# A change to a kernel

A Trainium2 kernel in Tile. Each change is traced through the code before it is run; then its result is given, and at the end why.

## The inputs

From the reference program:

~~~python
D_MODEL = 1024
BATCH = 1
SEQ = 256
DEPTH = 2
HEAD_DIM = 64
N_HEADS_DIL = D_MODEL // 128
N_HEADS_FOX = D_MODEL // 128
BRANCH_W = N_HEADS_DIL * HEAD_DIM
D_SSM = BRANCH_W
SSM_GROUP = 16
N_SSM_GROUPS = D_SSM // SSM_GROUP
SSM_STATE = 64
DT_MIN = 1e-3
DT_MAX = 1e-1
DIL_PATTERNS = ((128, 1), (512, 4), (2048, 16))
ROPE_THETA = 500000.0
ROPE_DIM = HEAD_DIM // 4
Q_BLOCK = 128
N_MEM = 256
N_HEADS_X = 4
HEAD_DIM_X = D_MODEL // N_HEADS_X
D_FF = 2816
N_EXPERTS = 8
TOP_K = 2
D_FF_EXPERT = 1408
N_DENSE = (DEPTH + 1) // 2
N_MOE = DEPTH // 2
N_BRANCH = 3
DEEPNORM_ALPHA = (2 * DEPTH) ** 0.25
DEEPNORM_BETA = (8 * DEPTH) ** -0.25
LN_EPS = 1e-5
IN_SPLITS = (D_SSM, 3 * BRANCH_W, 3 * BRANCH_W, N_HEADS_FOX, N_BRANCH * D_MODEL)
N_IN = sum(IN_SPLITS)
kernel_name = "hybrid_s5_dilated_fox_moe_deepnorm"
F32 = jnp.float32
~~~

The reference program's inputs, by name, type and shape:

~~~text
x: float32 [1, 256, 1024]
mem: float32 [1, 256, 1024]
positions: int32 [1, 256]
w_in: float32 [2, 1024, 6664]
b_forget: float32 [2, 8]
ssm_lambda_re: float32 [2, 32, 64]
ssm_lambda_im: float32 [2, 32, 64]
ssm_log_dt: float32 [2, 32]
ssm_b_re: float32 [2, 32, 64, 16]
ssm_b_im: float32 [2, 32, 64, 16]
ssm_c_re: float32 [2, 32, 16, 64]
ssm_c_im: float32 [2, 32, 16, 64]
ssm_d: float32 [2, 512]
w_glu: float32 [2, 512, 512]
w_branch: float32 [2, 3, 512, 1024]
w_mix_out: float32 [2, 1024, 1024]
ln_mix_g: float32 [2, 1024]
ln_mix_b: float32 [2, 1024]
w_xq: float32 [2, 1024, 1024]
w_xk: float32 [2, 1024, 1024]
w_xv: float32 [2, 1024, 1024]
w_xo: float32 [2, 1024, 1024]
ln_x_g: float32 [2, 1024]
ln_x_b: float32 [2, 1024]
ffn_w_gate: float32 [1, 1024, 2816]
ffn_w_up: float32 [1, 1024, 2816]
ffn_w_down: float32 [1, 2816, 1024]
moe_w_router: float32 [1, 1024, 8]
moe_b_router: float32 [1, 8]
moe_w_gate: float32 [1, 8, 1024, 1408]
moe_w_up: float32 [1, 8, 1024, 1408]
moe_w_down: float32 [1, 8, 1408, 1024]
ln_ffn_g: float32 [2, 1024]
ln_ffn_b: float32 [2, 1024]
~~~

## The kernel

This version passes the check below. Parts that the changes do not touch are left out, as marked.

~~~python
import contextlib
import math
import concourse.bass as bass
import concourse.tile as tile
from concourse import mybir
from concourse.masks import make_identity
F32 = mybir.dt.float32
F32R = mybir.dt.float32r
I32 = mybir.dt.int32
U32 = mybir.dt.uint32
AF = mybir.ActivationFunctionType
ALU = mybir.AluOpType
AX = mybir.AxisListType
PSUM = bass.MemoryType.PSUM
P = 128
D = 1024
KT = 8
S = 256
NT = 2
DEPTH = 2
HD = 64
NH = 8
BW = 512
NPIECE = 16
NHX = 4
DFF = 2816
NE = 8
DFE = 1408
ALPHA = (2 * DEPTH) ** 0.25
LN_EPS = 1e-5
ROPE_THETA = 500000.0
ROPE_HALF = 8
NEG = -1e30
GELU_C = math.sqrt(2.0 / math.pi)
MAGIC = 12582912.0
TWO_PI_HI = 6.28125
TWO_PI_MID = 0.0019350051879882812
TWO_PI_LO = 3.0199157628e-07
PI_SAFE = 3.1415925
OFF_U = 0
OFF_DIL = BW
OFF_FOX = BW + 3 * BW
OFF_F = BW + 6 * BW
OFF_G = OFF_F + NH
HALVES = (slice(0, 512), slice(512, 1024))
class Trunk:
    def __init__(self, tc, a, out):
        self.tc, self.nc, self.a, self.out = tc, tc.nc, a, out
        self.depth = 2
        self.plan, self.issued, self.pos, self.raw = [], 0, 0, {}
        self.sides, self.later = [], []
        self.ahead, self.ready = [], []
    def tick(self):
        for item in list(self.later):
            item[0] -= 1
            if item[0] <= 0:
                self.later.remove(item)
                item[1]()
        for side in list(self.sides):
            side[2] += side[1]
            while side[2] >= 1:
                side[2] -= 1
                if next(side[0], self) is self:
                    self.sides.remove(side)
                    break
    def after(self, units, fn):
        self.later.append([units, fn])
    def flush(self):
        while self.later:
            self.later.pop(0)[1]()
    def side(self, gen, rate):
        self.sides.append([gen, rate, 0.0])
        return gen
    def rate(self, gen, rate):
        for side in self.sides:
            if side[0] is gen:
                side[1] = rate
    def finish(self, gen):
        self.sides = [x for x in self.sides if x[0] is not gen]
        for _ in gen:
            pass
    def run(self):
        tc = self.tc
        with (
            tc.tile_pool(name="const", bufs=1) as self.const,
            tc.tile_pool(name="small", bufs=2) as self.small,
            tc.tile_pool(name="split", bufs=4) as self.splits,
            tc.tile_pool(name="slot", bufs=18) as self.slots,
            tc.tile_pool(name="mm", bufs=3, space=PSUM) as self.mm,
            tc.tile_pool(name="aux", bufs=5, space=PSUM) as self.aux,
        ):
            self.make_plan()
            self.ident = self.const.tile([P, P], F32, name="ident")
# ... lines 94 to 105 left out
    def slot(self, shape, dt=F32, name="slot"):
        return self.slots.tile(shape, dt, name=name, tag="slot")
    def bank(self, pool, name="bank"):
        return pool.tile([P, 512], F32, name=name, tag=pool.name)
    def work(self, shape, name, dt=F32):
        return self.small.tile(shape, dt, name=name, tag="work", bufs=8)
    def sm(self, shape, name, dt=F32, bufs=2):
        return self.small.tile(shape, dt, name=name, tag=name, bufs=bufs)
    def make_plan(self):
        a = self.a
        def ws(w, k, c0, c1):
            n = 2048 // k
            v = w.rearrange("(k p) n -> p k n", p=P)
            for c in range(c0, c1, n):
                self.plan.append((v[:, :, c:c + n], k, n))
        def xs(w, c0, c1, kt=KT):
            v = w.rearrange("(k p) n -> p k n", p=P)
            for c in range(c0, c1, 512):
                n = min(512, c1 - c)
                for k in range(0, kt, 4):
                    self.plan.append((v[:, k:k + 4, c:c + n], 4, n))
        def down(w, k):
            v = w.rearrange("(k p) n -> p k n", p=P)
            for i in range(0, k, 2):
                m = min(2, k - i)
                self.plan.append((v[:, i:i + m, :], m, D))
# ... lines 132 to 165 left out
    def load_raw(self, item):
        src, k, n = item
        t = self.slot([P, k, n], name="raw")
        self.nc.sync.dma_start(t, src)
        return t
    def prefetch(self, end):
        while self.issued < min(len(self.plan), end):
            self.raw[self.issued] = self.load_raw(self.plan[self.issued])
            self.issued += 1
    def next_raw(self):
        self.prefetch(self.pos + 1 + self.depth)
        self.pos += 1
        return self.raw.pop(self.pos - 1)
    def split(self, raw, keep=False):
        k, n = raw.shape[1], raw.shape[2]
        if keep:
            t = self.slot([P, 2, k, n], F32R, name="split")
        else:
            t = self.splits.tile([P, 2, k, n], F32R, name="split", tag="split")
        with self.queued():
            self.nc.scalar.copy(t[:, 0], raw)
            self.rest = self.nc.vector.tensor_sub(t[:, 1], raw, t[:, 0].bitcast(F32))
        return t[:, 0], t[:, 1]
    @contextlib.contextmanager
    def queued(self):
        with contextlib.ExitStack() as stack:
            for i in self.ahead:
                stack.enter_context(self.tc.issue_after(i.ins))
            yield
    @contextlib.contextmanager
    def in_order(self):
        cur = self.nc.cur_bb
        traced = cur.bb.instructions
        before = traced[-1]
        yield
        start = next(k for k in reversed(range(len(traced))) if traced[k] is before) + 1
        last = {}
        for i in traced[start:]:
            if i.engine in last:
                self.tc.add_manual_dep(i, last[i.engine], mybir.DependencyInfo(
                    mybir.DependencyClass.NoSync, mybir.DependencyReason.DATA), reason="in_order")
            last[i.engine] = i.name
    def parts(self, dst, ps, scale=1.0):
        first = self.nc.scalar.mul(dst[0], ps, scale)
        hi = dst[0].bitcast(F32)
        if scale == 1.0:
            self.nc.vector.tensor_sub(dst[1], ps, hi)
        else:
            self.nc.vector.scalar_tensor_tensor(dst[1], ps, scale, hi, op0=ALU.mult, op1=ALU.subtract)
        return first
    def mm3(self, ps, left, right, first, last):
        (lh, ll), (rh, rl) = left, right
        mm = self.nc.tensor.matmul
        mm(ps, lh, rh, start=first, stop=False)
        mm(ps, lh, rl, start=False, stop=False)
        mm(ps, ll, rh, start=False, stop=last)
    def gemm_ws(self, chunks, k, mov, evac):
        w = 1024 // k
        pair = 0
        for _ in range(chunks):
# ... lines 226 to 228 left out
            for c in range(0, n, w):
# ... lines 230 to 240 left out
                self.tick()
    def gemm_xs(self, groups, stat, evac, mid=None, kt=KT):
        for g in range(groups):
            ps, held = None, []
            for half in range(kt // 4):
                raw = self.next_raw()
                n = raw.shape[2]
                if ps is None:
                    ps = [self.bank(self.mm)[:, :n] for _ in range(NT)]
                def one(t, k, parts):
                    for j in range(2):
                        s = slice(t * P, t * P + P)
                        self.mm3(ps[t], (stat[0][:, k + j, s], stat[1][:, k + j, s]),
                                 (parts[0][:, j], parts[1][:, j]), k + j == 0, k + j == kt - 1)
# ... lines 255 to 271 left out
    def banks4(self, name):
        b = [self.bank(self.mm, name) for _ in range(3)] + [self.bank(self.aux, name)]
        return [b[0:2], b[2:4]]
    def gemm_down(self, k, stat, last=3):
        ps = self.banks4("down")
        def one(t, n, kk, parts):
            s = slice(n * 512, n * 512 + 512)
            self.mm3(ps[t][n], stat(kk, t), (parts[0][:, 0, s], parts[1][:, 0, s]), kk == 0, kk == k - 1)
# ... lines 280 to 298 left out
    def make_constants(self):
# ... lines 300 to 303 left out
        self.causal = c.tile([P, 384], F32, name="causal")
# ... lines 305 to 307 left out
        self.tri = c.tile([P, S], F32, name="tri")
        nc.gpsimd.memset(self.tri, 1.0)
        nc.gpsimd.affine_select(self.tri, self.tri, pattern=[[1, S]], compare_op=ALU.is_ge, fill=0.0,
                                base=0, channel_multiplier=-1)
        pi = c.tile([P, 2], I32, name="pi")
        nc.gpsimd.iota(pi[:, 0:1], pattern=[[1, 1]], base=0, channel_multiplier=1)
        pf = c.tile([P, 2], F32, name="pf")
        nc.vector.tensor_copy(pf[:, 0:1], pi[:, 0:1])
        self.fsel = fs = c.tile([32, 5], F32, name="fsel")
# ... lines 317 to 322 left out
        self.fwt = fw = c.tile([32, 6], F32, name="fwt")
# ... lines 324 to 327 left out
        self.fq = c.tile([P, S], F32, name="fq")
        self.fk = c.tile([P, S], F32R, name="fk")
        nc.gpsimd.memset(self.fq, 0.0)
        nc.gpsimd.memset(self.fk.bitcast(F32), 0.0)
        fi = c.tile([P, 2, 8], I32, name="fi")
        nc.gpsimd.iota(fi[:, 0], pattern=[[-1, 8]], base=16, channel_multiplier=1)
        nc.vector.tensor_single_scalar(fi[:, 1], fi[:, 0], 7, op=ALU.bitwise_and)
        self.fmask = c.tile([P, 8], F32, name="fmask")
        nc.vector.tensor_copy(self.fmask, fi[:, 1])
        nc.vector.tensor_scalar(self.fmask, self.fmask, 0.0, None, op0=ALU.is_equal)
        self.neghalf = c.tile([P, 1], F32, name="neghalf")
        nc.gpsimd.memset(self.neghalf, -0.5)
        self.bforget = c.tile([P, DEPTH, NH], F32, name="bforget")
        src = self.a["b_forget"]
        nc.sync.dma_start(self.bforget, bass.AP(tensor=src.tensor, offset=src.offset,
                                                ap=[[0, P], [1, DEPTH * NH]]))
# ... lines 344 to 346 left out
        self.gmask = c.tile([P, 4], F32, name="gmask")
# ... lines 348 to 350 left out
        self.hmask = c.tile([P, 2], F32, name="hmask")
        nc.vector.tensor_scalar(self.hmask[:, 0:1], pf[:, 0:1], 64.0, None, op0=ALU.is_lt)
        nc.vector.tensor_scalar(self.hmask[:, 1:2], pf[:, 0:1], 64.0, None, op0=ALU.is_ge)
        self.cb = c.tile([P, 4, P], F32, name="cb")
# ... lines 355 to 363 left out
        self.dilbias = c.tile([P, 384], F32, name="dilbias")
# ... lines 365 to 370 left out
    def sincos(self, ang, sin, cosm1, w):
        nc = self.nc
        nc.vector.tensor_scalar(w, ang, 1.0 / (2 * math.pi), MAGIC, op0=ALU.mult, op1=ALU.add)
        nc.vector.tensor_scalar_add(w, w, -MAGIC)
        for part in (TWO_PI_HI, TWO_PI_MID, TWO_PI_LO):
            nc.vector.scalar_tensor_tensor(ang, w, -part, ang, op0=ALU.mult, op1=ALU.add)
        nc.vector.tensor_scalar(ang, ang, PI_SAFE, -PI_SAFE, op0=ALU.min, op1=ALU.max)
        nc.scalar.activation(sin, ang, AF.Sin)
        nc.scalar.activation(w, ang, AF.Sin, scale=0.5)
        nc.vector.scalar_tensor_tensor(cosm1, w, -2.0, w, op0=ALU.mult, op1=ALU.mult)
    def rope_tables(self):
        import numpy as np
        nc, c = self.nc, self.const
        pos = c.tile([P, NT], I32, name="pos")
        nc.sync.dma_start(pos, self.a["positions"].rearrange("o (t p) -> p (o t)", p=P),
                          allow_slow_non_contiguous=True)
        posf = c.tile([P, NT], F32, name="posf")
        nc.vector.tensor_copy(posf, pos)
        inv = np.float32(ROPE_THETA) ** (-np.arange(0, 16, 2, dtype=np.float32) / np.float32(16))
        freq = c.tile([P, ROPE_HALF], F32, name="freq")
        for j in range(ROPE_HALF):
            nc.gpsimd.memset(freq[:, j:j + 1], float(inv[j]))
        ang = c.tile([P, NT, ROPE_HALF], F32, name="ang")
        for t in range(NT):
            nc.vector.tensor_scalar_mul(ang[:, t], freq, posf[:, t:t + 1])
        self.rcos = c.tile([P, NT, ROPE_HALF], F32, name="rcos")
        self.rsin = c.tile([P, NT, ROPE_HALF], F32, name="rsin")
        w = c.tile([P, NT, ROPE_HALF], F32, name="rw")
        self.sincos(ang, self.rsin, self.rcos, w)
        nc.vector.tensor_scalar_add(self.rcos, self.rcos, 1.0)
    def to_features(self, src, t, dst):
        for h in range(2):
            self.half_features(src, t, h, dst)
    def half_features(self, src, t, h, dst, scale=1.0):
        self.parts([m[:, 4 * h:4 * h + 4, t * P:t * P + P] for m in dst], self.turned(src, h), scale)
    def turned(self, src, h):
        ps = self.bank(self.aux, "tp").rearrange("p (a b) -> p a b", a=4)
        for i in range(4):
            k = 4 * h + i
            self.nc.tensor.transpose(ps[:, i], src[:, k * P:(k + 1) * P], self.ident)
        return ps
    def x_features(self, t):
        if t == 0:
            self.xt = self.new_features("xt")
        self.to_features(self.x[:, t], t, self.xt)
    def new_features(self, name):
        return (self.slot([P, KT, S], F32R, name=name + "h"), self.slot([P, KT, S], F32R, name=name + "l"))
    def load_x(self):
        self.x = self.slot([P, NT, D], name="x")
        src = self.a["x"].rearrange("o (t p) d -> p (o t) d", p=P)
        for t in range(NT):
            for h in range(2):
                s = slice(h * 512, h * 512 + 512)
                self.nc.sync.dma_start(self.x[:, t, s], src[:, t, s])
            self.prefetch(t + 1)
    def load_gb(self, g, b):
        gb = self.slot([P, 2, D], name="gb")
        for i, src in enumerate((g, b)):
            self.nc.sync.dma_start(gb[:, i], bass.AP(tensor=src.tensor, offset=src.offset,
                                                     ap=[[0, P], [1, D]]))
        return gb
    def residual(self, ps, t, n):
        x = self.x[:, t, HALVES[n]]
        self.nc.vector.scalar_tensor_tensor(x, x, ALPHA, ps[n], op0=ALU.mult, op1=ALU.add)
    def statistics(self, src):
        st = self.sm([P, 2, 6], "lnst")
        for n in range(2):
            self.nc.vector.bn_stats(st[:, n], src[n])
        return self.aggregate(st)
    def aggregate(self, st):
        nc = self.nc
        mv = self.sm([P, 2], "lnmv")
        nc.vector.bn_aggr(mv, st.rearrange("p a b -> p (a b)"))
        rs = self.sm([P, 2], "lnrs")
        nc.vector.tensor_scalar_add(rs[:, 0:1], mv[:, 1:2], LN_EPS)
        nc.gpsimd.tensor_tensor(rs[:, 1:2], rs[:, 0:1], self.neghalf, op=ALU.pow)
        return mv[:, 0:1], rs[:, 1:2]
    def scale_shift(self, dst, src, mean, rstd, gb, s):
        nc = self.nc
        nc.vector.scalar_tensor_tensor(dst, src, mean, gb[:, 0, s], op0=ALU.subtract, op1=ALU.mult)
        nc.vector.scalar_tensor_tensor(dst, dst, rstd, gb[:, 1, s], op0=ALU.mult, op1=ALU.add)
    def normalize(self, t, gb):
        x = [self.x[:, t, s] for s in HALVES]
        mean, rstd = self.statistics(x)
        for n, s in enumerate(HALVES):
            self.scale_shift(x[n], x[n], mean, rstd, gb, s)
    def add_norm(self, ps, gb, t):
        for n in range(2):
            self.residual(ps[t], t, n)
        self.normalize(t, gb)
    def ssm_params(self):
# ... lines 462 to 473 left out
        ps = self.bank(self.aux, "lam")
# ... lines 475 to 479 left out
        self.dskip = c.tile([P, DEPTH * 4], F32, name="dskip")
        nc.vector.tensor_copy(self.dskip, ps[:, 3 * n:3 * n + 8])
        lre, lim, dt, are, ang, sn, cm, w, th, e1, e2, den, t1, t2, nr, ni = (lam[:, j] for j in range(16))
# ... lines 483 to 494 left out
        nc.vector.tensor_tensor(small, t1, are, op=ALU.is_equal)
# ... lines 496 to 509 left out
        self.quo = c.tile([P, 2, n], F32, name="quo")
# ... lines 511 to 518 left out
        self.lam = c.tile([P, 2, n], F32, name="lam")
        self.ph2 = c.tile([P, 2, n], F32, name="ph2")
        self.rad2 = c.tile([P, n], F32, name="rad2")
# ... lines 522 to 524 left out
        yield
    def double_angle(self, dst, ph):
        nc = self.nc
        q = self.sm(list(ph.shape), f"dbl{ph.shape[2]}")
        nc.vector.tensor_add(q[:, 0], ph[:, 0], ph[:, 1])
        nc.vector.tensor_sub(q[:, 1], ph[:, 0], ph[:, 1])
        nc.vector.tensor_mul(dst[:, 0], q[:, 0], q[:, 1])
        nc.vector.scalar_tensor_tensor(dst[:, 1], ph[:, 0], 2.0, ph[:, 1], op0=ALU.mult, op1=ALU.mult)
    def complex_mul(self, dst, src, p, w, conj=False):
        nc = self.nc
        a, b = src.shape[2], src.shape[3]
        ws = []
        for j in range(2):
            x = w[:, j, :2 * a * b].rearrange("p (j a b) -> p j a b", j=2, b=b)
            nc.vector.tensor_mul(x, src, p[:, j][:, None, :, None].to_broadcast([P, 2, a, b]))
            ws.append(x)
        sub, add = (ALU.add, ALU.subtract) if conj else (ALU.subtract, ALU.add)
        nc.vector.tensor_tensor(dst[:, 0], ws[0][:, 0], ws[1][:, 1], op=sub)
        nc.vector.tensor_tensor(dst[:, 1], ws[0][:, 1], ws[1][:, 0], op=add)
# ... lines 544 to 588 left out
        ps = self.bank(self.aux, "cb")
# ... lines 590 to 624 left out
        def output(k, s):
            py = self.bank(self.aux, "ssmy").rearrange("p (m c) -> p m c", c=P)
            rows = [slice(32 * q, 32 * q + 32) for q in range(4)]
            nc.tensor.matmul(py[:, 0], self.cb[:, k], ue[:, k, 0], start=True, stop=False)
            for m, dst, src in ((0, slice(1, P), slice(0, P - 1)), (1, slice(0, P), slice(0, P))):
                for j in range(2):
                    for q, r in enumerate(rows):
                        nc.tensor.matmul(py[r, m, dst], ct[:, 1 - m, j, 4 * k + q], s[:, j, q, src],
                                         start=m == 1 and j == 0, stop=j == 1, tile_position=(0, r.start))
            nc.vector.scalar_tensor_tensor(uy[:, 1, k].rearrange("p (c m) -> p m c", m=2), ue[:, k],
                                           self.dskip[:, l * 4 + k:l * 4 + k + 1], py[:, :2],
                                           op0=ALU.mult, op1=ALU.add)
# ... lines 637 to 688 left out
    def few_weights(self, src, keep=False):
        nc = self.nc
        w = self.sm([P, KT, 8], "wfew", bufs=1)
        nc.sync.dma_start(w, src.rearrange("(k p) n -> p k n", p=P))
        pool, tag = (self.slots, "slot") if keep else (self.splits, "split")
        wp = pool.tile([P, KT, 2, 8, 8], F32R, name="wfewp", tag=tag)
        wide = w[:, :, None, :].to_broadcast([P, KT, 8, 8])
        nc.scalar.copy(wp[:, :, 0], wide)
        nc.vector.tensor_sub(wp[:, :, 1], wide, wp[:, :, 0].bitcast(F32))
        return wp.rearrange("p k a r n -> p k (a r n)")
    def few_outputs(self, wp):
        ps = self.bank(self.aux, "few")[:, :S]
        for k in range(KT):
            for i in range(2):
                self.nc.tensor.matmul(ps, wp[:, k], self.xt[i][:, k], start=k == i == 0, stop=k == KT - 1 and i == 1)
        z = self.work([72, S], "fewz")
        self.nc.scalar.copy(z, ps[:72])
        return z
    def forget_bias(self, l):
# ... lines 708 to 712 left out
        ps = self.bank(self.aux, "flog")
# ... lines 714 to 716 left out
        z, e, u, d, lg, m = (w[:, j] for j in range(6))
# ... lines 718 to 744 left out
        for i, dst in ((0, self.fq[:32]), (3, self.fk[:32])):
# ... lines 746 to 749 left out
        yield
    def heads(self, qk, v, yt, bias, forget=False):
        nc = self.nc
        spans = ((0, slice(0, P)), (1, slice(P, 384)))
# ... lines 754 to 784 left out
        def turn(h):
            p = st[h]
            pt = self.bank(self.aux, "pt")
            for c in range(3):
                nc.tensor.transpose(pt[:, c * P:(c + 1) * P], p[:, c * P:(c + 1) * P], self.ident)
            st[h] = self.work([P, 512], "pts")
            nc.scalar.copy(st[h][:, :384], pt[:, :384])
        def values(hp):
            o = self.bank(self.aux, "py")
            for kt, (q, c) in enumerate(((slice(0, S), slice(0, S)), (slice(P, S), slice(S, 384)))):
                for j, r in enumerate(halves):
                    h = 2 * hp + j
                    nc.tensor.matmul(o[r, q], v[:, kt, h * HD:(h + 1) * HD], st[h][:, c], start=kt == 0,
                                     stop=kt == 1, tile_position=(0, r.start))
            nc.scalar.copy(yt[:, 0, hp], o[:, :S])
            nc.vector.tensor_sub(yt[:, 1, hp], o[:, :S], yt[:, 0, hp].bitcast(F32))
# ... lines 801 to 822 left out
    def dil_features(self, dq, dqk, j, h):
        nc = self.nc
        ps = self.bank(self.aux, "dqt").rearrange("p (a b) -> p a b", a=2)
        for i in range(2):
            c = j * BW + (2 * h + i) * P
            for t in range(NT):
                nc.tensor.transpose(ps[:, i, t * P:(t + 1) * P], dq[:, t, c:c + P], self.ident)
        if j == 0:
            nc.scalar.mul(dqk[:, 0, 2 * h:2 * h + 2], ps, HD ** -0.5)
        else:
            nc.scalar.copy(dqk[:, 1, 2 * h:2 * h + 2], ps)
    def branch(self, n, yt, gate):
        nc = self.nc
        def evac(g, t, ps):
            y, m = gate[:, t, HALVES[g]], self.merged[:, t, HALVES[g]]
            if n == 2:
                nc.vector.scalar_tensor_tensor(m, y, 1.0, ps, op0=ALU.add, op1=ALU.mult)
                return
            w = self.work([P, 512], "brw")
            nc.vector.scalar_tensor_tensor(w, y, 1.0, ps, op0=ALU.add, op1=ALU.mult)
            nc.vector.tensor_add(m, m, w)
            if n == 0:
                self.after(1 + t, lambda: self.half_features(self.merged[:, t], t, g, self.mergedp, 0.5))
        self.gemm_xs(2, (yt[:, 0], yt[:, 1]), evac, kt=4)
    def gates(self, gate, first, groups):
        self.gemm_xs(groups, self.xt, lambda g, t, ps: self.nc.scalar.activation(
            gate[:, t, HALVES[first + g]], ps, AF.Tanh, scale=0.5))
    def mixer(self, l):
        nc = self.nc
        def ssm_all():
            if l == 0:
                yield from self.ssm_params()
                yield from self.ssm_layer_params(0)
            yield from self.ssm_steps(l)
# ... lines 857 to 888 left out
        def evac_fqk(j, ps):
            if j < 2:
                nc.scalar.mul(fqk[:, 0, 2 * j:2 * j + 2], ps, HD ** -0.5)
            else:
                nc.scalar.copy(fqk[:, 1, 2 * j - 4:2 * j - 2], ps)
# ... lines 894 to 923 left out
        def evac_glu(j, ps):
            fs = slice(2 * j, 2 * j + 2)
            nc.scalar.activation(w[:, 1, fs], ps, AF.Tanh, scale=0.5)
            nc.vector.scalar_tensor_tensor(w[:, 0, fs], w[:, 1, fs], 1.0, w[:, 0, fs], op0=ALU.add, op1=ALU.mult)
            nc.scalar.mul(yts[:, 0, fs], w[:, 0, fs], 0.25)
            nc.vector.scalar_tensor_tensor(yts[:, 1, fs], w[:, 0, fs], 0.25, yts[:, 0, fs].bitcast(F32),
                                           op0=ALU.mult, op1=ALU.subtract)
# ... lines 931 to 939 left out
        ps = self.gemm_down(KT, lambda k, t: tuple(m[:, k, t * P:t * P + P] for m in mp))
        self.flush()
        return ps, gb
    def load_mem(self):
        self.mem = self.slot([P, NT, D], name="mem")
        self.nc.sync.dma_start(self.mem, self.a["mem"].rearrange("o (t p) d -> p (o t) d", p=P))
        self.mt = self.new_features("mt")
    def norm_during(self, ps, gb):
        self.add_norm(ps, gb, 0)
        self.after(1, lambda: self.add_norm(ps, gb, 1))
        self.after(3, lambda: self.x_features(0))
        self.after(6, lambda: self.x_features(1))
    def cross_keys(self):
        kt = self.new_features("xk")
        self.gemm_ws(4, 8, self.mt, lambda j, ps: self.parts([m[:, 2 * j:2 * j + 2] for m in kt], ps))
        return kt
    def cross(self, l, ps, gb):
        nc = self.nc
        vx = [self.slot([P, NT, D], F32R, name="xv") for _ in range(2)]
        def values(g):
            s = slice(g * 512, g * 512 + 512)
            self.gemm_xs(1, self.mt, lambda _, t, ps: self.parts([m[:, t, s] for m in vx], ps))
# ... lines 962 to 966 left out
        at = self.new_features("at")
# ... lines 968 to 985 left out
        def turn(h):
            p = st[h]
            pt = self.bank(self.aux, "xpt").rearrange("p (m q) -> p m q", m=2)
            for t in range(NT):
                for m in range(2):
                    nc.tensor.transpose(pt[:, m, t * P:(t + 1) * P], p[:, t * S + m * P:t * S + (m + 1) * P],
                                        self.ident)
            st[h] = [self.work([P, 2, S], "pts", F32R) for _ in range(2)]
            self.parts(st[h], pt)
        def combine(h):
            pts = st.pop(h)
            po = self.bank(self.aux, "xo").rearrange("p (i q) -> p i q", i=2)
            for i in range(2):
                c = (2 * h + i) * P
                for m in range(2):
                    self.mm3(po[:, i], [v[:, m, c:c + P] for v in vx], [p[:, m] for p in pts], m == 0, m == 1)
            hs = slice(2 * h, 2 * h + 2)
            self.parts([m[:, hs] for m in at], po)
        def evac(h, ps):
            self.parts([m[:, 2 * h:2 * h + 2] for m in qt], ps, 256 ** -0.5)
            self.after(2, lambda: weights(h))
            self.after(4, lambda: turn(h))
        self.gemm_ws(4, 8, self.xt, evac)
        gb = self.load_gb(self.a["ln_x_g"][l], self.a["ln_x_b"][l])
# ... lines 1010 to 1013 left out
        if l == DEPTH - 1:
            self.depth = 5
            self.router(l)
        ps = self.gemm_down(KT, lambda k, t: tuple(m[:, k, t * P:t * P + P] for m in at), last=(3, 5)[l])
        return ps, gb
    def ffn(self, l, ps, gb):
        nc = self.nc
        self.norm_during(ps, gb)
        self.kt = self.cross_keys()
        self.flush()
        setup = None
        hts = []
        for j in range(DFF // 256):
            if j % 2 == 0:
                hts.append(self.slot([P, 2, 4, S], F32R, name="ht"))
            if j == 3:
                setup = self.side(self.ssm_layer_params(1), 0.6)
            ht, f = hts[-1], slice(2 * (j % 2), 2 * (j % 2) + 2)
            sil = self.work([P, 2, S], "sil")
            self.gemm_ws(1, 8, self.xt, lambda _, ps: nc.scalar.activation(sil, ps, AF.Silu))
            hf = self.work([P, 2, S], "hf")
            self.gemm_ws(1, 8, self.xt, lambda _, ps: nc.vector.tensor_mul(hf, sil, ps))
            nc.scalar.copy(ht[:, 0, f], hf)
            nc.vector.tensor_sub(ht[:, 1, f], hf, ht[:, 0, f].bitcast(F32))
        self.finish(setup)
        gb = self.load_gb(self.a["ln_ffn_g"][l], self.a["ln_ffn_b"][l])
        def stat(k, t):
            return tuple(hts[k // 4][:, i, k % 4, t * P:t * P + P] for i in range(2))
        ps = self.gemm_down(DFF // P, stat, last=5)
        for t in range(NT):
            self.add_norm(ps, gb, t)
    def router(self, l):
        nc, i = self.nc, l // 2
        self.wr = self.few_weights(self.a["moe_w_router"][i], True)
        self.brt = self.sm([P, NE], "brt", bufs=1)
        src = self.a["moe_b_router"][i]
        nc.sync.dma_start(self.brt, bass.AP(tensor=src.tensor, offset=src.offset, ap=[[0, P], [1, NE]]))
        self.io = self.sm([P, 8], "io8", bufs=1)
        nc.gpsimd.iota(self.io, pattern=[[1, 8]], base=0, channel_multiplier=0, allow_small_or_imprecise_dtypes=True)
        self.idgate = self.work([P, NT, P + 2 * NE], "idgate", F32R)
        for t in range(NT):
            nc.gpsimd.tensor_copy(self.idgate[:, t, :P], self.ident)
        self.alpha = self.sm([P, P], "alpha", bufs=1)
        nc.gpsimd.tensor_scalar_mul(self.alpha, self.ident, ALPHA)
        self.slotio = []
        for j in range(2):
            io = self.sm([P, P], f"slotio{j}", bufs=1)
            nc.gpsimd.iota(io, pattern=[[1, P]], base=j * P + 1, channel_multiplier=0,
                           allow_small_or_imprecise_dtypes=True)
            self.slotio.append(io)
    def enter(self, ps, gb):
        nc, x = self.nc, self.x
        st = [self.sm([P, 2, 6], "lnst") for _ in range(NT)]
        xt = self.xt = self.new_features("xt")
        xp = self.xp = [self.slot([P, NT, D], F32R, name=f"xp{j}") for j in range(2)]
        acc = self.banks4("acc")
        lg = self.sm([P, NT, NE], "lg", bufs=1)
        top = self.sm([P, NT, NE], "top", bufs=1)
        ix = self.sm([P, NT, NE], "rix", U32, bufs=1)
        ixf = self.sm([P, NT, 2], "ixf", bufs=1)
        one = self.sm([P, NT, 2, NE], "one", bufs=1)
        sel = self.sm([P, NT, NE], "sel", bufs=1)
        self.key = self.sm([P, NT, NE], "key", bufs=1)
        rl = [None] * NT
        def half(t, n):
            self.residual(ps[t], t, n)
            nc.vector.bn_stats(st[t][:, n], x[:, t, HALVES[n]])
        def shift(t, n, mv):
            s = x[:, t, HALVES[n]]
            self.scale_shift(s, s, *mv, gb, HALVES[n])
        def part(t, n, i):
            s = HALVES[n]
            if i == 0:
                nc.scalar.copy(xp[0][:, t, s], x[:, t, s])
            else:
                nc.vector.tensor_sub(xp[1][:, t, s], x[:, t, s], xp[0][:, t, s].bitcast(F32))
        def turn(t, h):
            tp = self.turned(x[:, t], h)
            self.featured = nc.scalar.copy(xt[0][:, 4 * h:4 * h + 4, t * P:t * P + P], tp)
            return tp
        def rest(t, h, tp):
            s = (slice(None), slice(4 * h, 4 * h + 4), slice(t * P, t * P + P))
            nc.vector.tensor_sub(xt[1][s], tp, xt[0][s].bitcast(F32))
        def logits(t, i):
            if i == 0:
                rl[t] = self.bank(self.aux, "rlog")[:, :P]
            for k in range(KT):
                nc.tensor.matmul(rl[t], xt[i][:, k, t * P:t * P + P], self.wr[:, k],
                                 start=k == i == 0, stop=k == KT - 1 and i == 1)
        def begin(t, n):
            nc.tensor.matmul(acc[t][n], self.alpha, x[:, t, HALVES[n]], start=True, stop=False)
        def added(t):
            nc.vector.tensor_add(lg[:, t], rl[t][:, :NE], self.brt)
            nc.vector.tensor_add(lg[:, t], lg[:, t], rl[t][:, 64:64 + NE])
        half(0, 0)
        half(0, 1)
# ... lines 1110 to 1123 left out
        shift(1, 1, mv)
        second.append(turn(1, 1))
        for n in range(2):
            part(1, n, 0)
# ... lines 1128 to 1137 left out
        begin(1, 0)
        for t in range(NT):
            nc.vector.max(top[:, t], lg[:, t])
            nc.vector.max_index(ix[:, t], top[:, t], lg[:, t])
        nc.vector.tensor_copy(ixf, ix[:, :, 0:2])
        wide = [P, NT, 2, NE]
        nc.vector.tensor_tensor(one, self.io[:, None, None, :].to_broadcast(wide),
                                ixf[:, :, :, None].to_broadcast(wide), op=ALU.is_equal)
        nc.vector.tensor_add(sel, one[:, :, 0], one[:, :, 1])
        pr = self.rank = self.bank(self.aux, "rank")
        nc.tensor.matmul(pr[:, :2 * NE], self.tri[:, :P], sel.rearrange("p t e -> p (t e)"), start=True, stop=False)
        nc.tensor.matmul(pr[:, NE:2 * NE], self.tri[:, P:], sel[:, 0], start=False, stop=True)
        part(1, 0, 1)
        begin(1, 1)
        nc.vector.tensor_mul(self.key, pr[:, :2 * NE].rearrange("p (t e) -> p t e", t=NT), sel)
        self.first_sel = self.choose(0, 0)
        part(1, 1, 1)
        self.choice = lg, top, one
        return acc
    def weigh(self):
        nc, pr = self.nc, self.rank
        lg, top, one = self.choice
        with self.tc.issue_after(self.gathered.ins):
            for t in range(NT):
                nc.tensor.matmul(pr[:, 2 * NE:3 * NE], self.tri[:, P:], self.key[:, t], start=t == 0, stop=t == 1)
        mxc = self.sm([P, 1], "mxc", bufs=1)
        nc.vector.tensor_reduce(mxc, pr[:, 2 * NE:3 * NE], AX.X, ALU.max)
        self.most = self.sm([P, 1], "most", I32, bufs=1)
        nc.vector.tensor_copy(self.most, mxc)
        g = self.sm([P, NT, 2], "rg", bufs=1)
        w = self.sm([P, NT, 2], "rs", bufs=1)
        nc.vector.tensor_sub(w[:, :, 0], top[:, :, 1], top[:, :, 0])
        nc.scalar.activation(w[:, :, 1], w[:, :, 0], AF.Exp)
        nc.vector.tensor_scalar_add(w[:, :, 0], w[:, :, 1], 1.0)
        nc.vector.reciprocal(g[:, :, 0], w[:, :, 0])
        nc.vector.tensor_mul(g[:, :, 1], w[:, :, 1], g[:, :, 0])
        nc.vector.tensor_mul(one, one, g[:, :, :, None].to_broadcast([P, NT, 2, NE]))
        nc.vector.tensor_add(lg, one[:, :, 0], one[:, :, 1])
        hi, lo = (self.idgate[:, :, P + j * NE:P + (j + 1) * NE] for j in range(2))
        nc.vector.tensor_copy(hi, lg)
        nc.vector.tensor_sub(lo, lg, hi.bitcast(F32))
    def choose(self, e, base):
        sel = self.work([P, NT, 2, P], "sel", F32R)
        wide = [P, NT, 2, P]
        self.chosen = self.nc.vector.tensor_tensor(
            sel, self.slotio[base // P][:, None, None, :].to_broadcast(wide),
            self.key[:, :, e:e + 2][:, :, :, None].to_broadcast(wide), op=ALU.is_equal)
        return sel
    def gather(self, e, base):
        nc = self.nc
        sel = self.first_sel or self.choose(e, base)
        self.first_sel = None
        xg = (self.slot([P, KT, 2 * P], F32R, name="xgh"), self.slot([P, KT, 2 * P], F32R, name="xgl"))
        for k in range(0, KT, 2):
            ps = self.bank(self.aux, "xg").rearrange("p (a b) -> p a b", a=2)
            for i in range(2):
                for n, (t, part) in enumerate(((0, 0), (0, 1), (1, 0), (1, 1))):
                    self.gathered = nc.tensor.matmul(ps[:, i], self.xp[part][:, t, (k + i) * P:(k + i + 1) * P],
                                     sel[:, t].rearrange("p j s -> p (j s)"), start=n == 0, stop=n == 3)
            nc.scalar.copy(xg[0][:, k:k + 2], ps)
            nc.vector.tensor_sub(xg[1][:, k:k + 2], ps, xg[0][:, k:k + 2].bitcast(F32))
        return xg, sel
    def places(self, sel, e):
        nc = self.nc
        st = self.work([P, S], "selt", F32R)
        ps = self.bank(self.aux, "selt")[:, :NT * 144].rearrange("p (t c) -> p t c", t=NT)
        for t in range(NT):
            nc.tensor.matmul(ps[:, t], sel[:, t, e % 2], self.idgate[:, t], start=True, stop=True)
        nc.scalar.copy(st.rearrange("p (t q) -> p t q", t=NT), ps[:, :, :P])
        gs = self.sm([P, 1], "gslot", bufs=3)
        nc.vector.tensor_reduce(gs, ps[:, :, P + e:P + e + NE + 1:NE], AX.XY, ALU.add)
        return st, gs
    def experts(self, base, raws, acc, begin=None):
        nc = self.nc
        pair = {0: self.gather(0, base)}
        info = {}
        if base == 0:
            begin()
        def quarters():
            if base == 0 and self.ready:
                yield self.ready.pop(0)
                yield self.ready.pop(0)
                return
            raw = raws()
            for c in range(0, 4, 2):
                yield self.split(raw[:, c:c + 2])
        def product(ps, xe, kk0, parts):
            for j in range(2):
                kk = kk0 + j
                self.mm3(ps, (xe[0][:, kk], xe[1][:, kk]), (parts[0][:, j], parts[1][:, j]),
                         kk == 0, kk == KT - 1)
            self.tick()
        def gated(gu, ht, c, n):
            sil = self.work([P, 512], "sil")
            nc.scalar.activation(sil[:, :n], gu[0], AF.Silu)
            nc.vector.tensor_mul(sil[:, :n], sil[:, :n], gu[1])
            self.after(3, lambda: turn(sil, ht, c, n))
        def turn(sil, ht, c, n):
            ps = self.bank(self.aux, "htp")
            f0, nf = c // P, n // P
            for i in range(nf):
                nc.tensor.transpose(ps[:, i * P:(i + 1) * P], sil[:, i * P:(i + 1) * P], self.ident)
            pv = ps[:, :n].rearrange("p (f s) -> p f s", s=P)
            nc.scalar.copy(ht[0][:, f0:f0 + nf], pv)
            nc.vector.tensor_sub(ht[1][:, f0:f0 + nf], pv, ht[0][:, f0:f0 + nf].bitcast(F32))
        def scatter(e, yp):
            st = info[e][0]
            for t in range(NT):
                for n in range(2):
                    s = slice(n * 512, n * 512 + 512)
                    b = self.bank(self.aux, "more") if base else acc[t][n]
                    for i in range(2):
                        nc.tensor.matmul(b, st[:, t * P:(t + 1) * P], yp[:, i, s], start=base > 0 and i == 0,
                                         stop=(base > 0 or e == NE - 1) and i == 1)
                    if base:
                        y = self.work([P, 512], "more")
                        nc.scalar.copy(y, b)
                        nc.vector.tensor_add(acc[t][n], acc[t][n], y)
        def look_up(e):
            info[e] = self.places(pair[e // 2][1], e)
        def next_pair(e):
            pair[e // 2] = self.gather(e, base)
        for e in range(NE):
            ej = e % 2
            xe = tuple(x[:, :, ej * P:(ej + 1) * P] for x in pair[e // 2][0])
            ht = (self.slot([P, 11, P], F32R, name="hth"), self.slot([P, 11, P], F32R, name="htl"))
            self.after(5, lambda e=e: look_up(e))
            for c in range(0, DFE, 512):
                n = min(512, DFE - c)
                gu = []
                for _ in range(2):
                    ps = self.bank(self.aux, "gu")[:, :n]
                    for half in range(2):
                        for q, parts in enumerate(quarters()):
                            product(ps, xe, half * 4 + 2 * q, parts)
                    gu.append(ps)
                self.ahead = []
                self.after(1, lambda gu=gu, ht=ht, c=c, n=n: gated(gu, ht, c, n))
            if ej == 1 and e + 1 < NE:
                self.after(5, lambda e=e: next_pair(e + 1))
            if e == NE - 1 and base == 0:
                self.gb = self.last_gb()
            pd = [self.bank(self.aux, "yd") for _ in range(2)]
            for i in range(0, 11, 2):
                raw = raws()
                for j in range(raw.shape[1]):
                    wh, wl = self.split(raw[:, j:j + 1])
                    for n in range(2):
                        s = slice(n * 512, n * 512 + 512)
                        self.mm3(pd[n], (ht[0][:, i + j], ht[1][:, i + j]), (wh[:, 0, s], wl[:, 0, s]),
                                 i + j == 0, i + j == 10)
                    self.tick()
            gs = info[e][1]
            yp = self.slot([P, 2, D], F32R, name="yp")
            for n in range(2):
                s = slice(n * 512, n * 512 + 512)
                nc.scalar.activation(yp[:, 0, s], pd[n], AF.Copy, scale=gs)
                nc.vector.scalar_tensor_tensor(yp[:, 1, s], pd[n], gs, yp[:, 0, s].bitcast(F32),
                                               op0=ALU.mult, op1=ALU.subtract)
            self.after(3, lambda e=e, yp=yp: scatter(e, yp))
        self.flush()
    def moe(self, l, ps, gb):
# ... lines 1300 to 1302 left out
        for _ in range(2):
            raw = self.next_raw()
            for c in range(0, 4, 2):
                self.ready.append(self.split(raw[:, c:c + 2], True))
        self.depth = depth
        self.prefetch(self.pos + 6)
        self.ahead = [self.rest]
        with self.queued(), self.in_order():
            acc = self.enter(ps, gb)
        def begin():
            self.ahead = [self.chosen, self.featured]
            with self.queued():
                self.weigh()
        self.last_gb = lambda: self.load_gb(self.a["ln_ffn_g"][l], self.a["ln_ffn_b"][l])
        self.experts(0, self.next_raw, acc, begin)
        again = iter(self.plan[start:])
        dst = self.out.rearrange("o (t p) d -> p (o t) d", p=P)
        def finish():
            stats = [self.statistics(acc[t]) for t in range(NT)]
            for t in range(NT):
                for n, s in enumerate(HALVES):
                    x = self.x[:, t, s]
                    self.scale_shift(x, acc[t][n], *stats[t], self.gb, s)
                    nc.sync.dma_start(dst[:, t, s], x)
        most = nc.values_load(self.most[0:1, 0:1], min_val=1, max_val=S * (S + 1) // 2)
        with tc.If(most > P * (P + 1) // 2) as more:
            self.experts(P, lambda: self.load_raw(next(again)), acc)
            finish()
        with more.Else():
            finish()
_INS = ['x', 'mem', 'positions', 'w_in', 'b_forget', 'ssm_lambda_re', 'ssm_lambda_im', 'ssm_log_dt',
# ... lines 1334 to 1337 left out
def kernel(**inputs):
# ... lines 1339 to 1343 left out
    for name in _INS:
        a = _np.ascontiguousarray(inputs[name])
        arrays[f"in_{name}_dram"] = a
        aps[name] = nc.dram_tensor(f"in_{name}_dram", a.shape, mybir.dt.from_np(a.dtype),
                                   kind="ExternalInput").ap()
    out = nc.dram_tensor("out_0_dram", (1, S, D), F32, kind="ExternalOutput").ap()
# ... lines 1350 to 1354 left out
~~~

## The check

Each version is built for the chip and then run in the instruction-level simulator with its race detector on. The run must end, and the outputs must be finite and agree with the reference within bounds. A version can fail by a data race, a semaphore race, a deadlock, NaN or inf, wrong values, a read of memory that it has not written, or a refusal by the build. The simulator fills memory that was never written with NaN and refuses most reads of bytes that still belong to an earlier tile. Tile gives a tile its slot at its first write; tiles of one tag take their slots in the order in which the code first writes them, while other ready work may be reordered; a deadlock over slots is found when the kernel is built. The race detector takes semaphore waits and drains, with what follows from them, as order. Queue order serves between TensorE's matmuls and transposes, except in the row-tile case below; on another engine it does not order a compute instruction's write after an earlier compute instruction's read, whatever the distance. It also counts as data races, when nothing orders them, two engines on one PSUM bank and 32-partition quadrant, reads included; two matmuls from different row tiles of one tiling mode into one bank and quadrant; and two Pool instructions in which different Q7 cores both read or both write the same 16 partitions, the cores being counted from each operand's start partition. A wait on an engine's compute instruction covers its earlier compute instructions. Most reads of SBUF or PSUM bytes last written under another tensor's name are refused, padding included.

## Change 1, to the kernel above

~~~diff
--- before.py
+++ after.py
@@ -1055,12 +1055,9 @@
             nc.gpsimd.tensor_copy(self.idgate[:, t, :P], self.ident)
         self.alpha = self.sm([P, P], "alpha", bufs=1)
         nc.gpsimd.tensor_scalar_mul(self.alpha, self.ident, ALPHA)
-        self.slotio = []
-        for j in range(2):
-            io = self.sm([P, P], f"slotio{j}", bufs=1)
-            nc.gpsimd.iota(io, pattern=[[1, P]], base=j * P + 1, channel_multiplier=0,
-                           allow_small_or_imprecise_dtypes=True)
-            self.slotio.append(io)
+        self.slotio = self.sm([P, S], "slotio", bufs=1)
+        nc.gpsimd.iota(self.slotio, pattern=[[1, S]], base=1, channel_multiplier=0,
+                       allow_small_or_imprecise_dtypes=True)
     def enter(self, ps, gb):
         nc, x = self.nc, self.x
         st = [self.sm([P, 2, 6], "lnst") for _ in range(NT)]
@@ -1073,7 +1070,9 @@
         ixf = self.sm([P, NT, 2], "ixf", bufs=1)
         one = self.sm([P, NT, 2, NE], "one", bufs=1)
         sel = self.sm([P, NT, NE], "sel", bufs=1)
-        self.key = self.sm([P, NT, NE], "key", bufs=1)
+        self.below = self.sm([P, NT, NE], "below", bufs=1)
+        self.slots2 = self.sm([P, NT, 2], "slots2", bufs=1)
+        prod = self.sm([P, NT, 2, NE], "prod", bufs=1)
         rl = [None] * NT
         def half(t, n):
             self.residual(ps[t], t, n)
@@ -1144,24 +1143,45 @@
         nc.vector.tensor_tensor(one, self.io[:, None, None, :].to_broadcast(wide),
                                 ixf[:, :, :, None].to_broadcast(wide), op=ALU.is_equal)
         nc.vector.tensor_add(sel, one[:, :, 0], one[:, :, 1])
+        nc.vector.tensor_tensor(prod, self.io[:, None, None, :].to_broadcast(wide),
+                                ixf[:, :, :, None].to_broadcast(wide), op=ALU.is_gt)
+        nc.vector.tensor_add(self.below, prod[:, :, 0], prod[:, :, 1])
         pr = self.rank = self.bank(self.aux, "rank")
         nc.tensor.matmul(pr[:, :2 * NE], self.tri[:, :P], sel.rearrange("p t e -> p (t e)"), start=True, stop=False)
-        nc.tensor.matmul(pr[:, NE:2 * NE], self.tri[:, P:], sel[:, 0], start=False, stop=True)
+        nc.tensor.matmul(pr[:, NE:2 * NE], self.tri[:, P:], sel[:, 0], start=False, stop=False)
+        for t in range(NT):
+            for i in range(NT):
+                nc.tensor.matmul(pr[:, i * NE:(i + 1) * NE], self.tri[:, P:], self.below[:, t], start=False,
+                                 stop=t == i == 1)
         part(1, 0, 1)
         begin(1, 1)
-        nc.vector.tensor_mul(self.key, pr[:, :2 * NE].rearrange("p (t e) -> p t e", t=NT), sel)
-        self.first_sel = self.choose(0, 0)
+        nc.vector.tensor_mul(prod, one, pr[:, :2 * NE].rearrange("p (t e) -> p t e", t=NT)[:, :, None, :]
+                             .to_broadcast(wide))
+        nc.vector.tensor_reduce(self.slots2, prod, AX.X, ALU.add)
+        self.first_sel = self.choose_packed(0)
         part(1, 1, 1)
-        self.choice = lg, top, one
+        self.choice = lg, top, one, sel
         return acc
     def weigh(self):
         nc, pr = self.nc, self.rank
-        lg, top, one = self.choice
+        lg, top, one, sel = self.choice
+        self.key = self.sm([P, NT, NE], "key", bufs=1)
         with self.tc.issue_after(self.gathered.ins):
             for t in range(NT):
-                nc.tensor.matmul(pr[:, 2 * NE:3 * NE], self.tri[:, P:], self.key[:, t], start=t == 0, stop=t == 1)
+                nc.tensor.matmul(pr[:, 2 * NE:3 * NE], self.tri[:, P:], self.below[:, t], start=t == 0, stop=t == 1)
+        off = self.sm([P, 2, NE], "off", bufs=1)
+        nc.vector.tensor_copy(off[:, 0], pr[:, 2 * NE:3 * NE])
+        nc.vector.tensor_scalar(off[:, 1], off[:, 0], float(P), 2.0 * S, op0=ALU.add, op1=ALU.min)
+        self.begins = self.sm([P, 2, NE], "begins", I32, bufs=1)
+        nc.vector.tensor_copy(self.begins, off)
+        nc.vector.tensor_sub(self.key, pr[:, :2 * NE].rearrange("p (t e) -> p t e", t=NT),
+                             off[:, 0:1].to_broadcast([P, NT, NE]))
+        nc.vector.tensor_mul(self.key, self.key, sel)
+        with self.tc.issue_after(self.gathered.ins):
+            for t in range(NT):
+                nc.tensor.matmul(pr[:, 3 * NE:4 * NE], self.tri[:, P:], self.key[:, t], start=t == 0, stop=t == 1)
         mxc = self.sm([P, 1], "mxc", bufs=1)
-        nc.vector.tensor_reduce(mxc, pr[:, 2 * NE:3 * NE], AX.X, ALU.max)
+        nc.vector.tensor_reduce(mxc, pr[:, 3 * NE:4 * NE], AX.X, ALU.max)
         self.most = self.sm([P, 1], "most", I32, bufs=1)
         nc.vector.tensor_copy(self.most, mxc)
         g = self.sm([P, NT, 2], "rg", bufs=1)
@@ -1179,24 +1199,53 @@
     def choose(self, e, base):
         sel = self.work([P, NT, 2, P], "sel", F32R)
         wide = [P, NT, 2, P]
-        self.chosen = self.nc.vector.tensor_tensor(
-            sel, self.slotio[base // P][:, None, None, :].to_broadcast(wide),
+        self.nc.vector.tensor_tensor(
+            sel, self.slotio[:, base:base + P][:, None, None, :].to_broadcast(wide),
             self.key[:, :, e:e + 2][:, :, :, None].to_broadcast(wide), op=ALU.is_equal)
         return sel
-    def gather(self, e, base):
-        nc = self.nc
-        sel = self.first_sel or self.choose(e, base)
-        self.first_sel = None
-        xg = (self.slot([P, KT, 2 * P], F32R, name="xgh"), self.slot([P, KT, 2 * P], F32R, name="xgl"))
+    def choose_packed(self, h):
+        nc = self.nc
+        slots = self.slots2
+        if h:
+            slots = self.sm([P, NT, 2], "slots2b", bufs=1)
+            nc.vector.tensor_scalar_add(slots, self.slots2, -float(h * S))
+        sel = self.work([P, NT, S], "psel", F32R)
+        for t in range(NT):
+            nc.vector.tensor_scalar(sel[:, t], self.slotio, slots[:, t, 0:1], None, op0=ALU.is_equal)
+            self.chosen = nc.vector.scalar_tensor_tensor(
+                sel[:, t], self.slotio, slots[:, t, 1:2], sel[:, t].bitcast(F32), op0=ALU.is_equal, op1=ALU.add)
+        return sel
+    def gather(self, h, sel):
+        nc = self.nc
+        if h == 0:
+            xe = self.slot([P, 2, KT, P], F32R, name="xe")
+            self.packed = [self.slot([P, n, 2 * S + P], name="packed") for n in (3, 3, 2)]
+            for t in self.packed:
+                nc.gpsimd.memset(t[:, :, 2 * S:], 0.0)
         for k in range(0, KT, 2):
             ps = self.bank(self.aux, "xg").rearrange("p (a b) -> p a b", a=2)
             for i in range(2):
                 for n, (t, part) in enumerate(((0, 0), (0, 1), (1, 0), (1, 1))):
                     self.gathered = nc.tensor.matmul(ps[:, i], self.xp[part][:, t, (k + i) * P:(k + i + 1) * P],
-                                     sel[:, t].rearrange("p j s -> p (j s)"), start=n == 0, stop=n == 3)
-            nc.scalar.copy(xg[0][:, k:k + 2], ps)
-            nc.vector.tensor_sub(xg[1][:, k:k + 2], ps, xg[0][:, k:k + 2].bitcast(F32))
-        return xg, sel
+                                                     sel[:, t], start=n == 0, stop=n == 3)
+            if h == 0:
+                nc.scalar.copy(xe[:, 0, k:k + 2], ps[:, :, :P])
+                nc.vector.tensor_sub(xe[:, 1, k:k + 2], ps[:, :, :P], xe[:, 0, k:k + 2].bitcast(F32))
+            for i in range(2):
+                nc.scalar.copy(self.packed[(k + i) // 3][:, (k + i) % 3, h * S:(h + 1) * S], ps[:, i])
+        return xe if h == 0 else None
+    def features(self, e, base):
+        nc = self.nc
+        j = base // P
+        at = nc.values_load(self.begins[0:1, j, e:e + 1], engines=(mybir.EngineType.Activation, mybir.EngineType.DVE),
+                            min_val=0, max_val=2 * S, skip_runtime_bounds_check_because=
+                            "a count of choices, of which there are 512, or the smaller of such a count and 512")
+        xe = self.slot([P, 2, KT, P], F32R, name="xe")
+        for i, t in enumerate(self.packed):
+            src, dst = t[:, :, bass.ds(at, P)], slice(3 * i, 3 * i + t.shape[1])
+            nc.scalar.copy(xe[:, 0, dst], src)
+            nc.vector.tensor_sub(xe[:, 1, dst], src, xe[:, 0, dst].bitcast(F32))
+        return xe
     def places(self, sel, e):
         nc = self.nc
         st = self.work([P, S], "selt", F32R)
@@ -1209,10 +1258,12 @@
         return st, gs
     def experts(self, base, raws, acc, begin=None):
         nc = self.nc
-        pair = {0: self.gather(0, base)}
-        info = {}
+        xes, sels, info = {}, {}, {}
         if base == 0:
+            xes[0] = self.gather(0, self.first_sel)
             begin()
+        else:
+            xes[0] = self.features(0, base)
         def quarters():
             if base == 0 and self.ready:
                 yield self.ready.pop(0)
@@ -1224,7 +1275,7 @@
         def product(ps, xe, kk0, parts):
             for j in range(2):
                 kk = kk0 + j
-                self.mm3(ps, (xe[0][:, kk], xe[1][:, kk]), (parts[0][:, j], parts[1][:, j]),
+                self.mm3(ps, (xe[:, 0, kk], xe[:, 1, kk]), (parts[0][:, j], parts[1][:, j]),
                          kk == 0, kk == KT - 1)
             self.tick()
         def gated(gu, ht, c, n):
@@ -1254,12 +1305,17 @@
                         nc.scalar.copy(y, b)
                         nc.vector.tensor_add(acc[t][n], acc[t][n], y)
         def look_up(e):
-            info[e] = self.places(pair[e // 2][1], e)
-        def next_pair(e):
-            pair[e // 2] = self.gather(e, base)
+            if e % 2 == 0:
+                sels[e // 2] = self.choose(e, base)
+            info[e] = self.places(sels[e // 2], e)
+        def gather_rest():
+            self.gather(1, self.choose_packed(1))
+        def next_features(e):
+            xes[e] = self.features(e, base)
         for e in range(NE):
-            ej = e % 2
-            xe = tuple(x[:, :, ej * P:(ej + 1) * P] for x in pair[e // 2][0])
+            xe = xes.pop(e)
+            if e == 0 and base == 0:
+                self.after(9, gather_rest)
             ht = (self.slot([P, 11, P], F32R, name="hth"), self.slot([P, 11, P], F32R, name="htl"))
             self.after(5, lambda e=e: look_up(e))
             for c in range(0, DFE, 512):
@@ -1273,8 +1329,8 @@
                     gu.append(ps)
                 self.ahead = []
                 self.after(1, lambda gu=gu, ht=ht, c=c, n=n: gated(gu, ht, c, n))
-            if ej == 1 and e + 1 < NE:
-                self.after(5, lambda e=e: next_pair(e + 1))
+            if e + 1 < NE:
+                self.after(3, lambda e=e: next_features(e + 1))
             if e == NE - 1 and base == 0:
                 self.gb = self.last_gb()
             pd = [self.bank(self.aux, "yd") for _ in range(2)]
~~~

### Trace

1. The diff, hunk by hunk.
 - `router`: two `[P, P]` iotas become one `slotio` `[P, 256]`, values 1..256, 1024 bytes in both forms.
 - `enter`: `key` moves out. `below`, `slots2` and `prod` come in (bufs=1, pool `small`). Four matmuls go into `rank` columns 0:16. `prod` and `slots2` feed `choose_packed(0)`.
 - `weigh`: `key`, `off` and `begins` are made; `rank` columns 16:24 hold offsets and 24:32 hold rank sums.
 - `choose`: slices `slotio`. `choose_packed` is new, with a `work` tile `[P, 2, 256]`.
 - `gather(h, sel)`: writes `xe` and three `packed` tiles (tag `slot`). `features` is new, with a register offset.
 - `experts`: pairs become `xes`/`sels`; `gather_rest` comes after 9 ticks and `next_features` after 3.

2. `rank` arithmetic. `tri[p, s]` is 1 for s >= p, so `tri[:, :P]` gives inclusive ranks and `tri[:, P:]` is all ones. `below[p,t,e]` counts the choices with `io > ixf`, that is, choices with an index below e. The loop adds `below[:, 0]` and `below[:, 1]` to both 8-column blocks. Column (t, e) therefore holds offset(e) + rank, and a chosen slot lies in 1..512. The first matmul covers 0:16 with `start=True`; it sets the written-bits of all 16 columns, so the five others accumulate. Values up to 512 are exact.

3. Does the later `start=True` in `weigh` spoil columns 0:16? The Trainium skill's PSUM page says that `first_mm` clears the bits of the whole bank, not the data. After it only 16:24 and then 24:32 are written, and 0:16 are only read. Each two-matmul group sits inside its own columns and is complete before the next `start`. Data intact.

4. `tensor_mul(prod, one, pr...to_broadcast(wide))`: one PSUM input and one SBUF input, free pattern 2 (step 8), 2 (step 0), 8 (step 1). VectorE may take at most one tensor input from PSUM, which holds. Three free dims also occur in `choose` (key steps 8, 1, 0), which builds. The reduction over X sums one nonzero in 8, so `slots2[t, j]` is the slot of choice j. The rewrite of `prod` waits for `pr`, which came through PE from `below`, which came from the old `prod`; that semaphore chain orders it.

5. `weigh`. `off[:, 0]` is offset(e), and `off[:, 1]` is min(offset + 128, 512). `key` = (offset + rank − offset) × sel, the local rank. Could the bank be read by DVE while PE writes? The 24:32 matmuls read `key`, whose subtraction was the DVE reader. The 16:24 matmuls follow the read in `enter`, and Tile serialises same-bank access by two engines. The rank sum is n(n+1)/2 as before: at most 32896 and at least 1, because some expert gets at least 64 choices. The comparison with 8256 still means n > 128.

6. `choose_packed`. h=0: `slotio` 1..256 against both slots. h=1: the slots minus 256. The two slots of a token differ, so the add gives 0 or 1. `scalar_tensor_tensor` writes `sel[:, t]` in place over its second tensor input at the same element address, so no shifted overlap exists. The F32R output read through a bitcast has its writer directly before it, under the same tile. The DRAIN alone would not make this read-after-write safe, but Tile emits the semaphore.

7. `gather`. For k=6, i=1: 7//3 = 2, 7%3 = 1, inside `packed[2]` with n=2. For k=2: features 2 and 3 go to `packed[0][2]` and `packed[1][0]`. `xe` for expert 0 is `ps[:, :, :P]`, columns 0..127, right since offset(0) = 0. Columns 0:256 come from h=0, 256:512 from h=1, 512:640 from the memset. Bytes per partition: 3·640·4 = 7680, under 8192; `xe` is 2·8·128·4 = 8192.

8. `features`. `at` is at most 512, and 512 + 128 = 640 is the width. Is every column written before the first read? `gather_rest` comes at tick 9 of expert 0. Expert 0 has 24 product ticks, and `next_features(1)` comes at tick 3 of the down part, tick 27. All columns have writers earlier in program order, under the `packed` name. The last expert has no successor, so experts 1..7 are loaded. The register loads name ACT and DVE, exactly the engines of the copy and the subtraction. `begins` is written in `begin()`, before any load.

9. A window may hold rows of later experts, or zeros. Do these leak into the output? `choose(e, base)` matches local ranks, so an unused slot has a zero column: `gs` = 0, `yp` = 0 and the row of `st` is zero. Rows are finite, so the product is 0. For base=128 with offset + 128 above 512, clamping moves the window, but such an expert has no rank above 128. Expert with n=200 at offset 312: begin 440, slots 441..512 are its ranks 129..200. Correct.

10. `look_up(e)`: even e builds the pair with `key[:, :, e:e+2]`, odd e reuses it, and `places` indexes `e % 2`. In the second pass `slotio[:, 128:256]` holds 129..256. Both uses match.

11. Slots of tag `slot` (18) in program order. Entering `enter`: x 1, gb 1, ready splits 4, raws 6, wr 1 = 13; xt and xp make 17. After `enter`, gb, xt and wr are dead, leaving 13. `packed` ×3 (the memsets write first) and `xe` make 17. By the first `next_raw` in the up product the four ready splits are consumed: 13. After `gather_rest` xp is dead: 11, then ht 2 = 13. Middle expert: x 1, packed 3, raws 6, ht 2, yp 1, next xe 1, next ht 2 = 16; the last adds gb and has no next xe. No allocation waits on a later tile. The line of `moe` that saves `depth` is left out, but there is headroom at these points.

12. Aux banks (5) at tick 9, since `gather_rest` stands ahead of `gated` in `later`: acc 1, the two `gu` of chunk 0 still awaiting `gated`, and the current `gu`, making 4. The `xg` banks use the fifth in turn. Does `xg` release depend on something later? Its readers are the ACT copies and, for h=1, no subtraction; their targets are `packed` slots already owned. So the fifth bank turns over and no cycle forms. `rank` was last read in `weigh`, earlier. This is tight but closes.

13. `work` (8): idgate, pair sel, selt, psel and one or two sil at tick 9, at most 6. Order edges: `ahead` holds the `chosen` of h=0 and `featured`, both earlier than what is queued behind them; `gathered` precedes both matmul pairs of `weigh`. No backward edge appears.

14. Space: `psel` replaces an equal `sel`, and `slotio` is unchanged in sum. Added are 64 + 16 + 128 + 64 + 64 + 16 = 352 bytes before padding. The total cannot be formed because tiles of pool `small` are left out, and growth is small.

15. Weighing. The arithmetic, coverage, slot counts and PSUM order all close. The riskiest new access is `t[:, :, bass.ds(at, P)]`; `min(…, 2.0 * S)` and the width `2 * S + P` with the memset close its range, and tick 9 against tick 27 closes its initialisation. Residual doubt lies in the tight aux count and the unseen space total. The forecast is a pass.

Verdict before the run: it passes the check (chance of passing: 80 in 100).

### Result

The version passed the check. It also gave the right result on a Trainium2 chip.

## Why change 1 passed

A near version deadlocked:

~~~text
DeadlockException: Deadlock detected!
Tile xtl_9052 (needed by I-9110, InstTensorTensor from kernel.py::1098) is waiting for a slot of tag 'slot' of pool 'slot' (bufs=18); all of that tag's slots are held by gb_8704, packed_9068, packed_9069, packed_9070, raw_8935, raw_8955, raw_8963, raw_9043, raw_9045, raw_9047, split_9031, split_9034, split_9037, split_9040, wfewp_8879, x_78, xp0_9053, xth_9051.
If the tiles on a line above must be live at the same time, raise bufs= for their tag or give some of them another tag.
  line 1406, in kernel: with tile.TileContext(nc) as tc:
~~~

From that version to this one:

~~~diff
--- before.py
+++ after.py
@@ -1074,7 +1074,4 @@
         self.slots2 = self.sm([P, NT, 2], "slots2", bufs=1)
         prod = self.sm([P, NT, 2, NE], "prod", bufs=1)
-        self.packed = [self.slot([P, n, 2 * S + P], name="packed") for n in (3, 3, 2)]
-        for t in self.packed:
-            nc.gpsimd.memset(t[:, :, 2 * S:], 0.0)
         rl = [None] * NT
         def half(t, n):
@@ -1221,6 +1218,9 @@
     def gather(self, h, sel):
         nc = self.nc
-        xe = self.slot([P, 2, KT, P], F32R, name="xe") if h == 0 else None
-        copies = []
+        if h == 0:
+            xe = self.slot([P, 2, KT, P], F32R, name="xe")
+            self.packed = [self.slot([P, n, 2 * S + P], name="packed") for n in (3, 3, 2)]
+            for t in self.packed:
+                nc.gpsimd.memset(t[:, :, 2 * S:], 0.0)
         for k in range(0, KT, 2):
             ps = self.bank(self.aux, "xg").rearrange("p (a b) -> p a b", a=2)
@@ -1234,5 +1234,5 @@
             for i in range(2):
                 nc.scalar.copy(self.packed[(k + i) // 3][:, (k + i) % 3, h * S:(h + 1) * S], ps[:, i])
-        return xe
+        return xe if h == 0 else None
     def features(self, e, base):
         nc = self.nc
~~~

The closest risk is tag `slot` with 18 slots. On entering `enter`, 13 are held: `x`, `gb`, four kept splits, six raws and `wfewp`. The two `xt` and two `xp` tiles make 17. In `gather`, the three `packed` memsets come after all of these in program order. The first takes slot 18; the others and `xe` wait only for `gb`, `wfewp` and the `xt` pair, whose last readers are all earlier instructions. With those four gone, 13 remain, and three `packed` plus `xe` give 17.

The near version put `nc.gpsimd.memset(t[:, :, 2 * S:], 0.0)` at the top of `enter`. Its message lists 18 holders: `gb`, three `packed`, six raws, four splits, `wfewp`, `x`, `xp0` and `xth`, with `xtl` waiting. Likely cycle: `wfewp` and `xth` are freed only after `logits`, whose `i == 1` half reads `xtl`; `xp0` and the splits serve the later gather and products; the `packed` tiles live on through `features`. The version with the allocation under `if h == 0:` in `gather` keeps the early tiles first.

The rule comes from the message (all slots of the tag held) and the check's statement that a slot is given at first write. The passing version also gave the right result on the chip.

The trace in hindsight. The forecast was right. Step 11 decided it: it counts 13, then 17 after `xt` and `xp`, then 13 again once `gb`, `xt` and `wr` die, then 17 with `packed` and `xe`, and it notes that the memsets write first. Step 11 leans on the left-out lines of `enter` and `moe` (the saved `depth`) for the holders; the near version's message confirms six raws, four splits, `gb` and `wfewp`. The build and run settle the doubts over the five `aux` banks in step 12 and the space total in step 14.

To carry over. When long-lived tiles join a full pool tag, count the slots held at their first write, and check that each release they or the next tiles need comes from an instruction traced earlier; moving only that first write before the short-lived tiles can deadlock.
